# A change to a kernel

A Trainium2 kernel in raw Bass. Each change is traced through the code before it is run; then its result is given, and at the end why.

## The inputs

From the reference program:

~~~python
D_MODEL = 1024
BATCH = 1
SEQ = 256
DEPTH = 2
DEC_BATCH = 8
DEC_SEQ = 8
PAST_LEN = 256
PAGE_SIZE = 128
N_A_LAYERS = DEPTH // 2
N_B_LAYERS = DEPTH - N_A_LAYERS
A_HEADS = 8
A_DV = D_MODEL // A_HEADS
A_DK = A_DV // 2
A_HK = A_HEADS * A_DK
A_HV = A_HEADS * A_DV
A_PROJ = 2 * A_HK + 2 * A_HV + 2 * A_HEADS
MLSTM_CHUNK = 64
B_HEADS = 8
B_HD = D_MODEL // B_HEADS
B_HW = B_HEADS * B_HD
MOBA_BLOCK = 256
MOBA_TOPK = 3
PROMPT_Q_BLOCK = 16
D_FF = 2816
EPS = 1e-6
kernel_name = "yoco_mlstm_moba_macaron_step"
F32 = jnp.float32
_drawn_inputs = setup_inputs
def setup_inputs(seed: int = 0) -> dict:
    key = jax.random.key(seed)
    ks = jax.random.split(key, 24)
    n_pages = PAST_LEN // PAGE_SIZE
    n_pool = (DEC_BATCH * n_pages * 5) // 4
    nrm = jax.random.normal
    x_prompt = nrm(ks[0], (BATCH, SEQ, D_MODEL), F32)
    x_sample = nrm(ks[1], (DEC_BATCH, DEC_SEQ, D_MODEL), F32)
    state_c = 0.1 * nrm(ks[2], (N_A_LAYERS, DEC_BATCH, A_HEADS, A_DK, A_DV), F32)
    state_n = 0.1 * nrm(ks[3], (N_A_LAYERS, DEC_BATCH, A_HEADS, A_DK), F32)
    state_m = 0.5 * nrm(ks[4], (N_A_LAYERS, DEC_BATCH, A_HEADS), F32)
    cache_k = nrm(ks[5], (n_pool, PAGE_SIZE, B_HEADS, B_HD), F32)
    cache_v = nrm(ks[6], (n_pool, PAGE_SIZE, B_HEADS, B_HD), F32)
    page_table = jax.random.permutation(ks[7], n_pool)[:DEC_BATCH * n_pages].reshape(DEC_BATCH, n_pages).astype(jnp.int32)
    g_norm = 1.0 + 0.02 * nrm(ks[8], (DEPTH, 3, D_MODEL), F32)
    w_ffn_in = nrm(ks[9], (DEPTH, 2, D_MODEL, 2 * D_FF), F32) * D_MODEL ** -0.5
    w_ffn_out = nrm(ks[10], (DEPTH, 2, D_FF, D_MODEL), F32) * D_FF ** -0.5
    w_in_a = nrm(ks[11], (N_A_LAYERS, D_MODEL, A_PROJ), F32) * D_MODEL ** -0.5
    b_gate_a = jnp.concatenate([0.1 * nrm(ks[12], (N_A_LAYERS, A_HEADS), F32),
                                3.0 + 0.1 * nrm(ks[13], (N_A_LAYERS, A_HEADS), F32)], axis=-1)
    g_head_a = 1.0 + 0.02 * nrm(ks[14], (N_A_LAYERS, A_HV), F32)
    w_out_a = nrm(ks[15], (N_A_LAYERS, A_HV, D_MODEL), F32) * A_HV ** -0.5
    g_kv = 1.0 + 0.02 * nrm(ks[16], (D_MODEL,), F32)
    w_kv = nrm(ks[17], (D_MODEL, 2 * B_HW), F32) * D_MODEL ** -0.5
    w_q_b = nrm(ks[18], (N_B_LAYERS, D_MODEL, B_HW), F32) * D_MODEL ** -0.5
    w_out_b = nrm(ks[19], (N_B_LAYERS, B_HW, D_MODEL), F32) * B_HW ** -0.5
    g_final = 1.0 + 0.02 * nrm(ks[20], (D_MODEL,), F32)
    return {"x_prompt": x_prompt, "x_sample": x_sample, "state_c": state_c, "state_n": state_n,
            "state_m": state_m, "cache_k": cache_k, "cache_v": cache_v, "page_table": page_table,
            "g_norm": g_norm, "w_ffn_in": w_ffn_in, "w_ffn_out": w_ffn_out, "w_in_a": w_in_a,
            "b_gate_a": b_gate_a, "g_head_a": g_head_a, "w_out_a": w_out_a, "g_kv": g_kv,
            "w_kv": w_kv, "w_q_b": w_q_b, "w_out_b": w_out_b, "g_final": g_final}
def setup_inputs(seed=0):
    import zlib
    import numpy as np
    out = dict(_drawn_inputs(seed))
    spreads = {}
    factors = {'g_head_a': 5.491, 'g_kv': 8.074, 'g_final': 8.649}
    for name, (base, spread) in spreads.items():
        noise = np.random.default_rng([zlib.crc32(name.encode()), seed]).standard_normal(out[name].shape)
        drawn = base * np.exp(spread * noise) if base else spread * noise
        out[name] = __import__('jax').numpy.asarray(drawn.astype(out[name].dtype))
    for name, factor in factors.items():
        out[name] = (out[name] * factor).astype(out[name].dtype)
    return out
~~~

## The kernel

This version passes the check below. Parts that the changes do not touch are left out, as marked.

~~~python
from contextlib import ExitStack
import concourse.bass as bass
from concourse import mybir
D = 1024
KT = D // 128
TP, NB, TS = 256, 8, 8
NS = NB * TS
T = TP + NS
FF = 2816
FK = FF // 128
HALF = FK // 2
H = 8
# ... lines 13 to 15 left out
NPG = PAST // PAGE
# ... lines 17 to 28 left out
P_G, P_HEAD, P_BI, P_BF = 0, 64, 72, 73
P_COLS = 74
N_A0, N_A1, N_A2, N_KV, N_B0, N_B1, N_B2, N_FIN = range(8)
# ... lines 32 to 35 left out
        self.eng, self.sem, self.n = eng, sem, 0
# ... lines 37 to 40 left out
def trunk_program(nc, w_in, w_out, w_a, w_oa, w_kv, w_q, w_ob, w_gate, xp_in, con_in, row_in,
# ... lines 42 to 47 left out
    with ctx:
        def sb(name, shape, dt=f32, where=ctx):
            return where.enter_context(nc.sbuf_tensor(name, shape, dt))
        def sem(name):
            return ctx.enter_context(nc.semaphore(name))
# ... lines 53 to 62 left out
        norm_room = sb("norm_room", [128, 4 * T])
        sq_hi, sq_lo = norm_r[:, 2 * T:3 * T], norm_r[:, 3 * T:4 * T]
        diag = norm_room[:, 2 * T:2 * T + 384]
        root, sqsum = norm_room[:, 0:T], norm_room[:, T:2 * T]
        sq = norm_room[:, 2 * T:4 * T].rearrange("p (s t) -> p s t", s=2)
        work = sb("work", [128, 6 * T])
        with ExitStack() as own:
            hs = sb("hs", [128, KT, 128], f32r, own)
            sel = sb("sel", [128, H, 128], f32r, own)
        keys_room = sb("keys_room", [128, NPG * 1024])
        gate, up, act = (work[:, 2 * T * i:2 * T * i + 2 * T].rearrange("p (s t) -> p s t", s=2) for i in range(3))
        v_part = work[0:NS, 0:512]
        pp = work[:, 0:768].rearrange("p (s k) -> p s k", s=2)
        pt = work[:, 768:1536].rearrange("p (s k) -> p s k", s=2)
        v_tok = sb("v_tok", [128, 3, H, DV + 1])
        con = sb("con", [128, C_COLS])
        row_room = sb("row_room", [128, R_COLS])
        row = row_room[0:8, :]
        xp = sb("xp", [128, P_COLS + KT * T])
        par, x = xp[:, 0:P_COLS], xp[:, P_COLS:].rearrange("p (k t) -> p k t", k=KT)
# ... lines 83 to 88 left out
        with ExitStack() as ov:
            with ExitStack() as own:
# ... lines 91 to 94 left out
                kwm = sb("kwm", [NS, 2, 4, DK], f32, own)
                rows = sb("rows", [128, T + 2 * TS], f32, own)
# ... lines 97 to 133 left out
        rooms = [[page_k[:, 0:1024], page_k[:, 1024:2048]], [keys_room[:, 0:1024], keys_room[:, 1024:2048]],
                      [row_room[:, 0:1024], norm_room[:, 0:1024]]]
        for at in (PAIR, 3 * PAIR):
            rooms.append([split_room[:, at:at + 1024], split_room[:, at + 1024:at + 2048]])
        ident, ones = con[:, C_ID:C_ID + 128], ones_r[:, :].bitcast(f32)
        spread_ident = ident.rearrange("p (a x) -> p a x", a=4)[:, :, 0:2 * TS]
        bank = [ctx.enter_context(nc.psum_tensor(f"bank{i}", [128, 512], f32)) for i in range(8)]
        score_bank = (bank[5], bank[1])
        state_part = [b[:, at:at + DV + 1] for b, at in ((bank[7], 0), (bank[7], 129), (bank[2], 129), (bank[2], 258))]
# ... lines 143 to 176 left out
        sq_done = sem("squares_done")
        sum_done = sem("square_sum_done")
# ... lines 179 to 190 left out
        y_gained = sem("y_chunk_times_gain")
        y_turned = sem("y_tile_transposed")
        y_gained_last = sem("y_last_chunk_tile_times_gain")
        x_last = sem("x_last_chunk_tile_ready")
        sq_last = sem("last_squares_tile_done")
        tok_total = sem("token_totals_done")
        tok_factor = sem("token_factors_of_y_done")
        y_even = sem("y_part_scaled_by_vector")
        y_odd = sem("y_part_scaled_by_scalar")
        tok_first = sem("first_seven_token_totals")
        mo_done = sem("last_m_gathered")
        spread_set = sem("spread_zeros_set")
        cp_out_s = sem("prompt_state_stored")
        gates_mm = sem("gates_multiplied")
        wg_gained = sem("gate_weights_times_gain")
# ... lines 206 to 280 left out
        at = 0
        U_FFN[0] = at; at += FFN_UNITS
        U_A = at; at += QKV_UNITS + O_UNITS
        U_OA = at; at += 4
        U_FFN[1] = at; at += FFN_UNITS
        U_KV = at; at += 8
        U_FFN[2] = at; at += FFN_UNITS
        U_Q = at; at += 4
        U_OB = at; at += 4
        U_FFN[3] = at; at += FFN_UNITS
        U_END = at
# ... lines 292 to 300 left out
        P_FFN = [0, P_OA, P_KV + 4, P_OB]
        HALVES = {1: ((10, 0),), 2: ((10, 1),), 3: ((11, 0),), 4: ((11, 1),), 5: ((12, 0),), 6: ((12, 1),),
                  7: ((13, 0), (13, 1))}
# ... lines 304 to 321 stand in the diff
        def raw_piece(q):
            k, e = PIECES[q]
            return raw[:, 0, 256 * k:256 * e].rearrange("p (c k x) -> p c k x", c=2, k=e - k)
# ... lines 325 to 346 left out
        def _(sp):
# ... lines 348 to 356 left out
            def ffn(f):
# ... lines 358 to 377 left out
                with sp.Fori(0, (FK - RAW) // RAW) as i:
# ... lines 379 to 400 left out
            def page_of(c, j):
                at = NPG * (c % NB) + j
                page = sp.value_load(pages[0:1, at:at + 1], min_val=0, max_val=kc_in.shape[0] - 1)
# ... lines 404 to 438 left out
            for t in range(3):
                sp.wait_ge(y_even, t + 1)
                sp.wait_ge(y_odd, t + 1)
                if t < 2:
                    sp.dma_start(y_out[128 * t:128 * t + 128, :], raw[:, t, 0:D]).then_inc(s_y, 16)
# ... lines 444 to 451 left out
        def _(pe):
# ... lines 453 to 464 left out
            def split_at_kt(count):
                return lambda kt: pe.wait_ge(hl_done, count + kt + 1)
# ... lines 467 to 487 left out
            def units(u, p, first, end, **kw0):
                for k in range(first, end):
                    pair_unit(u + k, p + k, u + k, p + k, **(kw0 if k == first else {}))
            def units_to_x(u, p, xbase, first, end, h_wait=None, begun=0):
                for k in range(first, end):
                    pair_unit(u + k, p + k, u + k, p + k, h_wait if k == 0 else None,
                              added=xbase + 2 * k - 2 if k >= 2 else None, last_of_h=(k == end - 1),
                              begun=begun if k == 1 else 0)
            def total(j):
                if j == 0:
                    pe.wait_ge(sum_first, 1)
                    pe.wait_ge(ones_set, 1)
                    pe.matmul(bank[6][:, 0:T], ones, sqsum[:, :], start=True, stop=True).then_inc(ssq_done, 1)
# ... lines 501 to 506 left out
            def first_units():
                pe.wait_ge(warm_set, 1)
                def zeros(count):
                    for _ in range(count):
# ... lines 511 to 536 left out
            def ffn(f, h_wait, between, behind=None, values=0):
# ... lines 538 to 553 left out
                with pe.Fori(0, (FK - 4) // 2) as i:
# ... lines 555 to 557 left out
                def out_chunk(m, m_at, wait_hidden):
                    out = bank[4 + m_at % 2][:, 0:T]
                    if m_at >= 2:
                        pe.wait_ge(x_ready, m + (XB[f] - 1))
                    for part in range(2):
                        pe.wait_ge(lo_done, m * 2 + (u + FK + part + 1))
                        s = (u + FK + part) % 2
                        for kt in range(HALF):
                            g = part * HALF + kt
                            if wait_hidden:
                                pe.wait_ge(hid_lo, FK * f + g + 1)
                            mm = passes(out, w_hi[:, s, kt * 128:kt * 128 + 128],
                                        w_lo[:, s, kt * 128:kt * 128 + 128],
                                        f_hi[:, g, :], f_lo[:, g, :], g == 0, g == FK - 1)
                        mm.then_inc(unit_done, 1)
                if values:
                    pe.wait_ge(v_kept, 4 * values)
# ... lines 575 to 583 stand in the diff
                first, last = kt == 0, kt == KT - 1
                if t < 2:
                    tok = slice(128 * t, 128 * t + 128)
                    pe.matmul(out, h_hi[:, kt, tok], wh, start=first, stop=False)
                    pe.matmul(out, h_lo[:, kt, tok], wh, start=False, stop=False)
                    return pe.matmul(out, h_hi[:, kt, tok], wl, start=False, stop=last)
                pe.matmul(out, hs[:, kt, :], wh, start=first, stop=False)
                return pe.matmul(out, hs[:, kt, :], wl, start=False, stop=last)
# ... lines 592 to 614 left out
            def gates():
# ... lines 616 to 618 left out
                for kt in range(KT):
                    g = 32 * (kt % 4)
                    mm = pe.matmul(bank[7][g:g + 32, 0:T], wg[:, kt, :], x[:, kt, :], start=(kt < 4), stop=(kt >= 4),
                                   tile_position=(0, g), skip_group_check=True)
                mm.then_inc(gates_mm, 1)
            def turn_rows():
                pe.wait_ge(rows_a, 1)
                pe.wait_ge(rows_b, 3)
                for t in range(3):
                    w = 128 if t < 2 else NS
                    pe.transpose(bank[6][0:w, t * 128:t * 128 + 128], rows[:, t * 128:t * 128 + w], ident)
                for a in range(4):
                    at = TP + 2 * TS * a
                    mm = pe.matmul(bank[6][SLOT * a:SLOT * a + SLOT, 384:392], rows[:, at:at + SLOT],
                                   ident[:, 96:104], start=True, stop=True, skip_group_check=True)
# ... lines 634 to 640 left out
            def turn_keys(t):
# ... lines 642 to 645 left out
                w = 128 if t < 2 else NS
                for hp in range(HP):
                    mm = pe.transpose(bank[6 + t % 2][0:w, hp * 128:hp * 128 + 128],
                                      kT[:, hp, t * 128:t * 128 + w], ident)
# ... lines 650 to 668 left out
            def scores_of_two(h):
# ... lines 670 to 677 left out
                for keys, queries, at in ((slice(0, 128), slice(0, 256), 0), (slice(128, 256), slice(128, 256), 256),
                                          (slice(256, 384), slice(256, 320), 384)):
                    w = queries.stop - queries.start
                    for g in range(2):
                        r = slice(64 * g, 64 * g + 64)
                        mm = pe.matmul(score_bank[g][:, at:at + w], kT[r, hp, keys], qT[r, hp, queries],
                                       start=True, stop=True)
                mm.then_inc(head_s, 1)
            def head_outputs(h):
# ... lines 687 to 702 left out
                for a in range(4):
                    at = 384 + 2 * TS * a
# ... lines 705 to 710 left out
                if h % 2 == 0:
                    for t in range(2):
                        for a in range(4):
                            pe.matmul(bank[2][32 * a:32 * a + 32, 0:DV + 1], kw[:, t, h * 64 + 32 * a:h * 64 + 32 * a + 32],
                                      v_tok[:, t, h + a // 2, :], start=(t == 0), stop=(t == 1),
                                      skip_group_check=True)
# ... lines 717 to 724 left out
            def head_turn(h):
# ... lines 726 to 730 left out
                pe.matmul(bank[3][:, TP:T], ot[:, 2, :], spread_ident, start=True, stop=True).then_inc(ot_tr, 1)
# ... lines 732 to 823 left out
            def cache_scores(b, groups=(0, 1)):
# ... lines 825 to 830 left out
                for g in groups:
# ... lines 832 to 839 left out
                    else:
                        keys = raw[:, raw_of_cache(b) % RAW, :].rearrange("p (j h k) -> p j h k", j=NPG, h=H)
                        for k in range(QB):
                            mm = pe.matmul(out[SLOT * k:SLOT * k + SLOT, 0:PAST], q_spread[:, QB * g + k, b // 4, own],
                                           keys[:, :, QB * g + k, :], start=False, stop=(b % 4 == 3),
                                           skip_group_check=True)
# ... lines 846 to 859 left out
            def new_outputs(q):
                outs = outs_of(q)
                pe.wait_ge(sm_tc, 6 * q + 6)
                for h in range(H):
                    k, r = h % QB, 2 * (h // QB) + q
                    pe.matmul(outs[h // QB][SLOT * k:SLOT * k + SLOT, :],
                              p_new[:, r, SLOT * k:SLOT * k + SLOT], v_tok[:, 2, h, 0:DV],
                              start=(q > 0 or h < QB), stop=False, skip_group_check=True)
            def cache_outputs(b):
# ... lines 869 to 879 left out
                for g in range(2):
                    r = 2 * g + q
                    for pg in range(NPG):
                        for k in range(QB):
                            v = (QB * g + k) * 128
                            mm = pe.matmul(outs[g][SLOT * k:SLOT * k + SLOT, :],
                                           p_spread[:, pg, r, k, own], values[pg][:, v:v + 128],
                                           start=False, stop=(b % 4 == 3 and pg == 1), skip_group_check=True)
# ... lines 888 to 890 left out
            def turn_early_outputs():
                pe.wait_ge(sm_oc, 2)
                for g in range(2):
                    mm = pe.transpose(bank[4][:, g * 128:g * 128 + 128], o_rows[:, 2 * g, :], ident)
                mm.then_inc(sm_ot, 1)
            def turn_late_outputs(g):
# ... lines 897 to 902 left out
                pe.transpose(bank[5 - g][:, 0:128], o_rows[:, 2 * g + 1, :], ident).then_inc(sm_ot, 1)
# ... lines 904 to 970 left out
                pe.wait_ge(pr_lo, kt + 1)
                pe.wait_ge(sm_lo, kt // 4 + 2)
            units_to_x(U_OB, P_OB, 4 * KT, 0, 4, attended_at_kt)
            ffn(3, split_at_kt(7 * KT), None, lambda: total(5))
# ... lines 975 to 994 stand in the diff
            pe.wait_ge(sq_last, 1)
            token_total(0).then_inc(tok_total, 1)
            turn_y(0, 4, KT - 1)
            pe.wait_ge(y_gained_last, 1)
            turn_y(0, KT - 1, KT).then_inc(y_turned, 1)
            pe.wait_ge(sq_last, 2)
            pe.wait_ge(rcol_root, 1)
            token_total(1)
            token_total(2).then_inc(tok_total, 1)
# ... lines 1004 to 1010 stand in the diff
            def split(n, n_at, r_val):
                for part in range(2):
                    split_half(n, n_at, r_val, part)
            def split_half(n, n_at, r_val, part):
# ... lines 1015 to 1019 left out
                sc.activation(w_hi[:, n_at % 2, part * w:part * w + w],
                              raw[:, raw_of(n_at) % RAW, part * w:part * w + w], ACT.Copy).then_inc(hi_done, 1)
# ... lines 1022 to 1029 left out
            def square(j, m):
                c = KT * (j - 1) + m
                if c >= 2:
                    sc.wait_ge(sum_done, c - 1)
# ... lines 1034 to 1036 left out
                        sc.wait_ge(rcol_done, j // 2)
                sc.activation(sq[:, m % 2, :], x[:, m, :], ACT.Square).then_inc(sq_done, 1)
            def h_split(m, norm):
                sc.activation(h_hi[:, m, :], x[:, m, :], ACT.Copy,
                              scale=par[:, P_G + KT * norm + m:P_G + KT * norm + m + 1]).then_inc(hh_done, 1)
            def y_gain(m):
                sc.activation(x[:, m, :], x[:, m, :], ACT.Copy,
                              scale=par[:, P_G + KT * N_FIN + m:P_G + KT * N_FIN + m + 1]).then_inc(y_gained, 1)
            def root_of(j):
                if j >= 1:
                    sc.wait_ge(sum_done, KT * j)
                    sc.activation(sq_hi, sqsum, ACT.Copy).then_inc(tot_hi, 1)
                sc.wait_ge(ssq_done, j + 1)
                if j >= 1:
                    sc.wait_ge(rms_done, j)
                sc.activation(root[:, :], bank[6][:, 0:T], ACT.Sqrt, bias=epsc[:, 0:1], scale=1.0 / D
                              ).then_inc(root_done, 1)
            def hidden(f, k, k_at):
# ... lines 1055 to 1060 left out
                sc.activation(dst, up[:, k_at % 2, :], ACT.Copy).then_inc(hid_hi, 1)
            def ffn(f, j_out, norm, post, xbase):
                u = U_FFN[f]
                post()
                with sc.Fori(1 if f == 0 else 0, (FK - 2) // 4) as i:
# ... lines 1066 to 1082 left out
            for q, (a, e) in enumerate(PIECES):
# ... lines 1084 to 1087 left out
                sc.activation(piece(w_hi[:, 0, :], q), raw_piece(q), ACT.Copy
# ... lines 1089 to 1093 left out
            def first_post():
                half = PAIR // 2
                sc.wait_ge(w1_half, 16)
                sc.activation(w_hi[:, 1, 0:half], raw[:, 1, 0:half], ACT.Copy).then_inc(hi_done, 1)
                sc.wait_ge(loaded[1], 16)
                sc.activation(w_hi[:, 1, half:PAIR], raw[:, 1, half:PAIR], ACT.Copy).then_inc(hi_done, 1)
                for i in range(2):
                    sc.activation(sq_room[:, 4 * i:4 * i + 4, :], x[:, 4 * i:4 * i + 4, :], ACT.Square
# ... lines 1102 to 1113 left out
                for i in range(2):
                    sc.activation(sel[32 * i:32 * i + 8, :, :],
                                  ident[0:8, 0:8].unsqueeze(2).to_broadcast([8, H, 128]), ACT.Copy).then_inc(sel_done, 1)
            ffn(0, 1, N_A1, first_post, 0)
            def gather_samples(count):
                sc.wait_ge(hl_done, count)
                for i, part in enumerate((h_hi, h_lo)):
                    sc.activation(hs[:, :, 64 * i:64 * i + 64], part[:, :, TP:T].bitcast(f32), ACT.Copy
                                  ).then_inc(hs_done, 1)
            def keep_prompt_values(i):
                sc.wait_ge(rcol_done, i // 2 + 1)
                for t in range(2):
                    sc.wait_ge(v_mm, 2 * i + t + 1)
                    sc.activation(v_tok[:, t, 4 * (i % 2):4 * (i % 2) + 4, 0:DV],
                                  V_BANKS[i][t].rearrange("p (h d) -> p h d", h=4), ACT.Copy,
                                  scale=rcol[:, t:t + 1]).then_inc(v_kept, 1)
            def lower_sample_values(i):
# ... lines 1131 to 1133 left out
                sc.activation(v_part, V_BANKS[i][2][64:128, :], ACT.Copy, scale=rcol[64:128, 2:3]).then_inc(v_half, 1)
            def tanh(c):
                sc.wait_ge(o_kept, c + 1)
                sc.activation(og[:, c, :], og[:, c, :], ACT.Tanh, scale=0.5).then_inc(tanh_done, 1)
# ... lines 1138 to 1141 left out
            for g in range(1, 4):
                sc.activation(og[0:16, g, :], bank[7][32 * g:32 * g + 16, 0:T], ACT.Copy).then_inc(g_parts, 1)
# ... lines 1144 to 1146 left out
            chain.link(sc.activation(fa[:, :], fa[:, :], ACT.Exp, scale=-1.0))
# ... lines 1148 to 1152 left out
            sc.activation(neg[:, T:384], fa[:, TP:T], ACT.Exp).then_inc(rows_b, 1)
            sc.wait_ge(mt_done, 1)
            sc.activation(rows[96:104, 0:T], mt[:, :], ACT.Exp, scale=-1.0).then_inc(rows_b, 1)
            sc.wait_ge(aw_done, 2)
            sc.activation(rows[32:40, 0:T], g40[0:8, :], ACT.Exp).then_inc(rows_b, 1)
            sc.wait_ge(rows_b, 1)
            sc.activation(neg_hl[0:8, :], neg[:, :], ACT.Copy).then_inc(neg_hi, 1)
# ... lines 1160 to 1170 left out
            sc.activation(cols[:, 2, 96:104], bank[6][:, 384:392], ACT.Copy).then_inc(cols_done, 1)
# ... lines 1172 to 1181 left out
            def head_squares(h):
# ... lines 1183 to 1185 left out
                sc.activation(den[:, :].unsqueeze(2),
                              bank[6][:, 0:3 * (DV + 1)].rearrange("p (t d) -> p t d", t=3)[:, :, DV:DV + 1],
                              ACT.Square).then_inc(ssq_h, 1)
# ... lines 1189 to 1191 left out
            def prompt_state(h):
# ... lines 1193 to 1195 left out
                sc.activation(cpn[:, :], bank[2][:, 0:DV + 1], ACT.Copy).then_inc(cp_done, 1)
            def head_scale(h):
# ... lines 1198 to 1200 left out
                for t in range(3):
                    sc.activation(ot[:, t, :], bank[6][:, t * (DV + 1):t * (DV + 1) + DV], ACT.Copy,
                                  scale=scl[:, t:t + 1]).then_inc(ot_done, 1)
# ... lines 1204 to 1241 left out
            def resplit(norm, n, x_last, stage):
                for m in range(KT):
# ... lines 1244 to 1247 left out
                    if m == KT - 2:
                        sc.wait_ge(x_ready, x_last)
# ... lines 1250 to 1289 left out
            def prompt_copy(h):
# ... lines 1291 to 1293 left out
                sc.activation(pt[:, h % 2, :], bank[6][:, 0:384], ACT.Copy).then_inc(pr_tc, 1)
            def prompt_hi(h):
                sc.wait_ge(pr_o, h + 1)
                sc.activation(h_hi[:, h, 0:TP], out_bank(h)[:, 0:TP], ACT.Copy).then_inc(pr_hi, 1)
# ... lines 1298 to 1302 left out
            def sample_rows(r, out):
                sc.activation(o_rows[:, r, :], out, ACT.Copy, scale=sst[:, 2, r:r + 1]
                              ).then_inc(sm_oc, 1)
            def early_hi():
                sc.wait_ge(sm_ot, 1)
                sc.activation(h_hi[:, :, TP:TP + SLOT], bank[4][:, 0:256].rearrange("p (h x) -> p h x", h=H),
                              ACT.Copy).then_inc(sm_hi, 1)
            def late_hi(g):
                sc.wait_ge(sm_ot, g + 2)
                sc.activation(h_hi[:, 4 * g:4 * g + 4, TP + SLOT:T],
                              bank[5 - g][:, 0:128].rearrange("p (h x) -> p h x", h=QB),
                              ACT.Copy).then_inc(sm_hi, 1)
# ... lines 1315 to 1364 left out
            sc.activation(rcol[:, 0:1], epsc[:, :], ACT.Sqrt)
            sc.wait_ge(sum_done, KT * 5 + 7)
            sc.wait_ge(tok_first, 1)
            def last_squares(a, e, count):
                sc.wait_ge(x_last, count)
                sc.activation(sq[:, 0, a:e], x[:, KT - 1, a:e], ACT.Square).then_inc(sq_last, 1)
            def token_root(count, a, e):
                sc.wait_ge(tok_total, count)
                sc.activation(rcol[:, a:e], bank[6][:, 320 + a:320 + e], ACT.Sqrt, bias=epsc[:, 0:1], scale=1.0 / D
                              ).then_inc(rcol_root, 1)
            def y_upper(t, count):
                sc.wait_ge(tok_factor, count)
                sc.wait_ge(y_turned, t + 1)
                sc.activation(y_room(t, 1), y_turned_half(t, 1), ACT.Copy, scale=rcol[:, t:t + 1]).then_inc(y_odd, 1)
            last_squares(0, 128, 1)
            last_squares(128, T, 2)
            token_root(1, 0, 1)
            y_upper(0, 1)
            token_root(2, 1, 3)
            y_upper(1, 2)
            y_upper(2, 2)
        @block.vector
        def _(ve):
# ... lines 1388 to 1404 left out
            def h_lo_of(m, norm, count):
                ve.wait_ge(hh_done, count)
                ve.scalar_tensor_tensor(out=h_lo[:, m, :], in0=x[:, m, :],
                                        scalar=par[:, P_G + KT * norm + m:P_G + KT * norm + m + 1],
                                        in1=h_hi[:, m, :].bitcast(f32), op0=ALU.mult, op1=ALU.subtract
                                        ).then_inc(hl_done, 1)
            def sum_lo(j):
                ve.wait_ge(tot_hi, j)
                ve.tensor_tensor(sq_lo, sqsum, sq_hi.bitcast(f32), ALU.subtract).then_inc(tot_lo, 1)
# ... lines 1414 to 1417 left out
            def token_factors():
                parts = "p (t c) -> p t c"
                chain.link(ve.tensor_tensor(diag[:, 0:256].rearrange(parts, t=2), rms[:, 0:256].rearrange(parts, t=2),
                                            ident.unsqueeze(1).to_broadcast([128, 2, 128]), ALU.mult))
                chain.link(ve.tensor_tensor(diag[:, 256:384].rearrange(parts, t=2),
                                            rms[:, TP:T].unsqueeze(1).to_broadcast([128, 2, 64]),
                                            ident.rearrange(parts, t=2), ALU.mult))
# ... lines 1425 to 1452 left out
            def ffn(f, norm, hbase, post):
                u, p = U_FFN[f], P_FFN[f]
                post()
                with ve.Fori(1 if f == 0 else 0, (FK - 2) // 4) as i:
# ... lines 1457 to 1483 left out
            def first_post():
# ... lines 1485 to 1493 left out
                ve.tensor_tensor(sqsum[:, :], sq_room[:, 0, :], sq_room[:, 1, :], ALU.add).then_inc(sum_first, 1)
# ... lines 1495 to 1507 left out
                gain = par[:, P_G + KT * N_A1:P_G + KT * N_A1 + KT]
# ... lines 1509 to 1579 left out
            ve.tensor_copy(rows[0:8, 0:T], tmp[:, :]).then_inc(rows_a, 1)
            ve.wait_ge(mt_done, 1)
            ve.tensor_copy(mo[:, 0:1], mt[:, TP - 1:TP]).then_inc(mo_done, 1)
# ... lines 1583 to 1587 left out
            for half in range(2):
                last = neg[:, T:384].rearrange("k (a s t) -> k a s t", a=4, s=2)[:, :, half, TS - 1:TS]
# ... lines 1590 to 1799 left out
            def prompt_lo(h):
                ve.wait_ge(pr_hi, h + 1)
                ve.tensor_tensor(h_lo[:, h, 0:TP], out_bank(h)[:, 0:TP], h_hi[:, h, 0:TP].bitcast(f32),
# ... lines 1803 to 1825 left out
            def early_lo():
                ve.wait_ge(sm_hi, 1)
                ve.tensor_tensor(h_lo[:, :, TP:TP + SLOT], bank[4][:, 0:256].rearrange("p (h x) -> p h x", h=H),
                                 h_hi[:, :, TP:TP + SLOT].bitcast(f32), ALU.subtract).then_inc(sm_lo, 1)
            def late_lo(g):
                ve.wait_ge(sm_hi, g + 2)
                ve.tensor_tensor(h_lo[:, 4 * g:4 * g + 4, TP + SLOT:T],
                                 bank[5 - g][:, 0:128].rearrange("p (h x) -> p h x", h=QB),
                                 h_hi[:, 4 * g:4 * g + 4, TP + SLOT:T].bitcast(f32), ALU.subtract).then_inc(sm_lo, 1)
# ... lines 1835 to 1882 left out
                rms_of(5)
            def add_last(a, e):
                m = KT - 1
                ve.wait_ge(unit_done, U_FFN[3] + FK + 2 * m + 2)
                ve.scalar_tensor_tensor(out=x[:, m, a:e], in0=bank[4 + m % 2][:, a:e], scalar=0.5,
                                        in1=x[:, m, a:e], op0=ALU.mult, op1=ALU.add).then_inc(x_last, 1)
            def last_gain(a, e, count):
                ve.wait_ge(sq_last, count)
                ve.tensor_scalar(x[:, KT - 1, a:e], x[:, KT - 1, a:e],
                                 par[:, P_G + KT * N_FIN + KT - 1:P_G + KT * N_FIN + KT], None, ALU.mult
                                 ).then_inc(y_gained_last, 1)
            def token_factor(count, a, e):
                ve.wait_ge(rcol_root, count)
                ve.reciprocal(rcol[:, a:e], rcol[:, a:e]).then_inc(tok_factor, 1)
            def y_lower(t, count):
                ve.wait_ge(tok_factor, count)
                ve.wait_ge(y_turned, t + 1)
                ve.tensor_scalar(y_room(t, 0), y_turned_half(t, 0), rcol[:, t:t + 1], None, ALU.mult).then_inc(y_even, 1)
            ffn(3, None, 0, after_ob)
            add_last(0, 128)
            add_last(128, T)
            last_gain(0, 128, 1)
            last_gain(128, T, 2)
            token_factor(1, 0, 1)
            y_lower(0, 1)
            token_factor(2, 1, 3)
            y_lower(1, 2)
            y_lower(2, 2)
        @block.gpsimd
        def _(gp):
            def add_squares(j, count=KT):
                for m in range(count):
                    c = KT * (j - 1) + m
                    gp.wait_ge(sq_done, c + 1)
                    if m == 0:
                        gp.wait_ge(ssq_done, j)
                        gp.tensor_copy(sqsum[:, :], sq[:, m % 2, :]).then_inc(sum_done, 1)
                    else:
                        gp.wait_ge(sum_done, c)
                        gp.tensor_tensor(sqsum[:, :], sqsum[:, :], sq[:, m % 2, :], ALU.add).then_inc(sum_done, 1)
# ... lines 1923 to 1932 left out
            gp.memset(rows[:, T:T + 2 * TS], 1.0)
            gp.memset(rows[:, 0:T], 0.0).then_inc(zero_done, 1)
# ... lines 1935 to 1961 left out
            gp.wait_ge(unit_done, U_Q)
            gp.memset(q_spread[:, :, :, :], 0.0).then_inc(spread_set, 1)
            gp.memset(p_spread[:, :, :, :, :], 0.0).then_inc(spread_set, 1)
            gp.memset(p_new[:, :, :], 0.0).then_inc(spread_set, 1)
            add_squares(5)
            add_squares(6, KT - 1)
def _constants():
    import numpy as np
    con = np.zeros((128, C_COLS), np.float32)
    p = np.arange(128)[:, None]
    con[:, C_ID:C_ID + 128] = np.eye(128)
# ... lines 1973 to 1975 left out
    ts = np.arange(NS)[None, :]
    con[:, C_CAP + 384:C_CAP + 448] = np.where((p < NS) & (p // TS == ts // TS) & (p <= ts), 0.0, -BIG)
# ... lines 1978 to 1983 left out
    con[:, C_SL:C_SL + 2] = np.array(slopes()).reshape(2, QB).T[np.arange(128) // SLOT]
# ... lines 1985 to 1991 left out
    starts[TP::TS] = True
# ... lines 1993 to 1996 left out
def _pair_units(w, first, second):
    import numpy as np
    a = w.reshape(KT, 128, -1)
    out = np.empty((len(first), 128, 2, KT, 128), w.dtype)
    for u, (i, j) in enumerate(zip(first, second)):
        out[u, :, 0] = a[:, :, i:i + 128].transpose(1, 0, 2)
        out[u, :, 1] = a[:, :, j:j + 128].transpose(1, 0, 2)
    return out.reshape(len(first), 128, PAIR)
# ... lines 2005 to 2007 left out
def _value_units(w):
    import numpy as np
    a = w.reshape(2, 4, 128, 2, 512)
    return np.ascontiguousarray(a.transpose(3, 0, 2, 1, 4)).reshape(4, 128, PAIR)
def kernel(**inputs):
# ... lines 2013 to 2017 left out
    w_ffn_in = a["w_ffn_in"].reshape(4, D, 2 * FF)
    w_ffn_out = a["w_ffn_out"].reshape(4, FF, D)
# ... lines 2020 to 2023 left out
    g = w_in_a[:, 2 * HK + 2 * HV:].reshape(KT, 128, 2 * H).transpose(1, 0, 2)
    gate_w[:, :, 0:16] = g
    par = np.zeros((128, P_COLS), np.float32)
    gains = [a["g_norm"][0, 0], a["g_norm"][0, 1], a["g_norm"][0, 2], a["g_kv"],
             a["g_norm"][1, 0], a["g_norm"][1, 1], a["g_norm"][1, 2], a["g_final"]]
    for i, v in enumerate(gains):
        par[:, P_G + KT * i:P_G + KT * i + KT] = v.reshape(KT, 128).T
    par[:, P_HEAD:P_HEAD + H] = a["g_head_a"][0].reshape(H, DV).T
    par[0:8, P_BI] = a["b_gate_a"][0, 0:8]
    par[32:40, P_BF] = a["b_gate_a"][0, 8:16]
    con, row = _constants()
    row[:, R_M0 + TP:R_M0 + T] = np.repeat(a["state_m"][0].T, TS, axis=1)
    xs = np.concatenate([a["x_prompt"].reshape(TP, D), a["x_sample"].reshape(NS, D)])
    c0 = np.empty((H, 2, DK, 4, DV + 1), np.float32)
    c0[..., 0:DV] = a["state_c"][0].reshape(4, 2, H, DK, DV).transpose(2, 1, 3, 0, 4)
    c0[..., DV] = a["state_n"][0].reshape(4, 2, H, DK).transpose(2, 1, 3, 0)
    w_in_units = np.stack([_pair_units(w, [128 * i for i in range(FK)], [FF + 128 * i for i in range(FK)])
                           for w in w_ffn_in])
    first = w_in_units[0, 0].reshape(128, 2, KT, 128)
    w_in_units[0, 0] = np.concatenate([first[:, :, a:e].reshape(128, -1) for a, e in PIECES], axis=1)
    x_rows = xs.reshape(T, KT, 128).transpose(2, 1, 0).reshape(128, KT * T)
    n_pool = a["cache_k"].shape[0]
    arrays = {
        "w_in": w_in_units,
        "w_out": np.ascontiguousarray(w_ffn_out.reshape(4, 2, HALF, 128, KT, 128).transpose(0, 4, 1, 3, 2, 5)
                                      ).reshape(4, 2 * KT, 128, OUTU),
        "w_a": np.concatenate([_pair_units(w_in_a, f, [c + 128 for c in f]) for f in a_first[:1]]
# ... lines 2051 to 2053 left out
        "w_kv": np.concatenate([_plain_units(a["w_kv"][:, 0:H * 128]), _value_units(a["w_kv"][:, H * 128:])]),
# ... lines 2055 to 2057 left out
        "xp_in": np.concatenate([par, x_rows], axis=1),
        "con_in": con, "row_in": row,
        "c0_in": c0.reshape(H, 128, 4, DV + 1),
        "kc_in": np.ascontiguousarray(a["cache_k"].transpose(0, 3, 2, 1)).reshape(n_pool, 128, H * PAGE),
        "vc_in": np.ascontiguousarray(a["cache_v"]).reshape(n_pool, 128, H * 128),
        "pt_in": np.ascontiguousarray(a["page_table"].reshape(1, NB * NPG)),
    }
    outs = {"y_out": (T, D), "k_out": (128, H, T), "v_out": (128, 3, H, DV), "cp_out": (H, DK, DV + 1),
            "cs_out": (H, 128, 4, DV + 1), "m_out": (8, 1 + NB)}
    nc = bacc.Bacc("TRN2", target_bir_lowering=False, num_devices=1)
    args = {n: nc.dram_tensor(n, v.shape, mb.dt.from_np(v.dtype), kind="ExternalInput").ap()
            for n, v in arrays.items()}
    args |= {n: nc.dram_tensor(n, s, mb.dt.float32, kind="ExternalOutput").ap() for n, s in outs.items()}
    trunk_program(nc, **args)
    r = run(nc, [arrays], core_ids=[0]).results[0]
    y = r["y_out"]
    y = np.concatenate([y[:TP], y[TP:].reshape(2, NS, D // 2).transpose(1, 0, 2).reshape(NS, D)])
    k = r["k_out"].transpose(2, 1, 0)
    v = r["v_out"].transpose(1, 0, 2, 3).reshape(3 * 128, H, DV)
    cp = r["cp_out"].reshape(1, 1, H, DK, DV + 1)
    cs = r["cs_out"].reshape(H, 2, DK, 4, DV + 1).transpose(3, 1, 0, 2, 4).reshape(1, NB, H, DK, DV + 1)
    out = (y[:TP].reshape(1, TP, D), y[TP:].reshape(NB, TS, D),
           cp[..., 0:DV], cp[..., DV],
           r["m_out"][:, 0].reshape(1, 1, H), k[:TP].reshape(1, TP, H, 128), v[:TP].reshape(1, TP, H, 128),
           cs[..., 0:DV], cs[..., DV], r["m_out"][:, 1:].T.reshape(1, NB, H),
           k[TP:].reshape(NB, TS, H, 128), v[TP:T].reshape(NB, TS, H, 128))
    return tuple(np.ascontiguousarray(o) for o in out)
~~~

## The check

Each version is built for the chip and then run in the instruction-level simulator with its race detector on. The run must end, and the outputs must be finite and agree with the reference within bounds. A version can fail by a data race, a semaphore race, a deadlock, NaN or inf, wrong values, a read of memory that it has not written, or a refusal by the build. The simulator fills memory that was never written with NaN and refuses most reads of bytes that still belong to an earlier tile. The race detector takes semaphore waits and drains, with what follows from them, as order. Queue order serves between TensorE's matmuls and transposes, except in the row-tile case below; on another engine it does not order a compute instruction's write after an earlier compute instruction's read, whatever the distance. It also counts as data races, when nothing orders them, two engines on one PSUM bank and 32-partition quadrant, reads included; two matmuls from different row tiles of one tiling mode into one bank and quadrant; and two Pool instructions in which different Q7 cores both read or both write the same 16 partitions, the cores being counted from each operand's start partition. A wait on an engine's compute instruction covers its earlier compute instructions. Most reads of SBUF or PSUM bytes last written under another tensor's name are refused, padding included.

## Change 1, to the kernel above

~~~diff
--- before.py
+++ after.py
@@ -304,18 +304,20 @@
         XB = [0, 2 * KT, 3 * KT, 5 * KT]
         Y_BANKS = ((0, 1), (2, 3), (7, 4))
         def y_place(t, m):
-            if t < 2:
-                return bank[Y_BANKS[t][m // 4]][:, 128 * (m % 4):128 * (m % 4) + 128]
-            r, c = NS * (m // 4), 128 * (m % 2)
-            return bank[Y_BANKS[t][m // 2 % 2]][r:r + NS, c:c + 128]
+            return bank[Y_BANKS[t][m // 4]][:, 128 * (m % 4):128 * (m % 4) + 128]
+        def y_pair_place(m):
+            return bank[Y_BANKS[2][m // 2]][:, 128 * (m % 2):128 * (m % 2) + 128]
         def y_room(t, half):
             w = 512 if t < 2 else 256
             return raw[:, t, w * half:w * half + w]
         def y_turned_half(t, half):
             return bank[Y_BANKS[t][half]][:, 0:512 if t < 2 else 256]
-        def token_parts(at, t):
-            out, rows = bank[6][:, 320 + t:321 + t], norm_room[:, at + 128 * t:at + min(128 * t + 128, T)]
-            return [(out, rows)] if t < 2 else [(out[0:NS], rows), (out[NS:2 * NS], rows)]
+        def token_total_of(at, t):
+            if t < 2:
+                rows = norm_room[:, at + 128 * t:at + 128 * t + 128]
+            else:
+                rows = norm_room[:, at + TP:at + T].unsqueeze(1).to_broadcast([128, 2, NS])
+            return bank[6][:, 320 + t:321 + t], rows
         def piece(t, q):
             k, e = PIECES[q]
             return t.rearrange("p (c k x) -> p c k x", c=2, k=KT)[:, :, k:e, :]
@@ -575,9 +577,12 @@
                     pe.wait_ge(v_sum, 2 * values)
                 out_chunk(0, 0, True)
                 out_chunk(1, 1, False)
-                with pe.Fori(0, (KT - 2) // 2) as i:
+                unrolled = 2 if f == 3 else 0
+                with pe.Fori(0, (KT - 2 - unrolled) // 2) as i:
                     for j in (2, 3):
                         out_chunk(i * 2 + j, j, False)
+                for m in range(KT - unrolled, KT):
+                    out_chunk(m, m, False)
             def value_tile(s, kt, t, out):
                 w = (kt % 4) * 512
                 wh, wl = w_hi[:, s, w:w + 512], w_lo[:, s, w:w + 512]
@@ -975,20 +980,20 @@
             pe.wait_ge(sum_done, KT * 5 + 7)
             pe.wait_ge(root_done, 6)
             for t in range(3):
-                for out, squares in token_parts(T, t):
-                    mm = pe.matmul(out, squares, ones[:, 0:1], start=(t == 0), stop=False, skip_group_check=True)
+                out, squares = token_total_of(T, t)
+                mm = pe.matmul(out, squares, ones[:, 0:1], start=(t == 0), stop=False, skip_group_check=True)
             mm.then_inc(tok_first, 1)
             def turn_y(t, first, end):
                 for m in range(first, end):
-                    y = x[:, m, 128 * t:min(128 * t + 128, T)]
-                    if t == 2 and m >= 4:
-                        mm = pe.matmul(y_place(t, m), y, ident, start=True, stop=True, skip_group_check=True)
-                    else:
-                        mm = pe.transpose(y_place(t, m), y, ident)
+                    mm = pe.transpose(y_place(t, m), x[:, m, 128 * t:128 * t + 128], ident)
+                return mm
+            def turn_sample_y(first, end):
+                for m in range(first, end):
+                    mm = pe.transpose(y_pair_place(m), x[:, m:KT:KT // 2, TP:T], ident)
                 return mm
             def token_total(t):
-                for out, squares in token_parts(2 * T, t):
-                    mm = pe.matmul(out, squares, ones[:, 0:1], start=False, stop=True, skip_group_check=True)
+                out, squares = token_total_of(2 * T, t)
+                mm = pe.matmul(out, squares, ones[:, 0:1], start=False, stop=True, skip_group_check=True)
                 return mm
             pe.wait_ge(y_gained, KT - 1)
             turn_y(0, 0, 4)
@@ -1004,7 +1009,7 @@
             turn_y(1, 0, KT - 1)
             pe.wait_ge(y_gained_last, 2)
             turn_y(1, KT - 1, KT).then_inc(y_turned, 1)
-            turn_y(2, 0, KT).then_inc(y_turned, 1)
+            turn_sample_y(0, KT // 2).then_inc(y_turned, 1)
         @block.scalar
         def _(sc):
             chain = Chain(sc, s_act)
~~~

### Trace

1. The hunks in order.
 - Hunk 1 (304): `y_place` loses its sample branch. `y_pair_place(m)` gives a 128-row square in bank 7 or 4. `token_parts` becomes `token_total_of`, which for t=2 returns one stationary operand [128, 2, 64] with a zero step and one output, bank 6 column 322.
 - Hunk 2 (575): for f == 3 the output loop does two trips, and chunks 6 and 7 follow unrolled. It touches banks 4 and 5, `lo_done`, `x_ready` and `unit_done`.
 - Hunk 3 (975): the first token totals become three matmuls instead of four. `turn_y` always takes 128 tokens and `turn_sample_y` is new. `token_total` emits one matmul.
 - Hunk 4 (1004): `turn_sample_y(0, 4)` replaces `turn_y(2, 0, 8)` and carries the third `y_turned` increment.

2. Is the set of chunks intact in the output loop? For f = 0, 1, 2, `unrolled` is 0. The Fori runs range(0, 3) with chunks 2..7, and `range(KT - 0, KT)` is empty. For f = 3 the Fori runs 0 and 1: i=0 gives m=2, 3 and i=1 gives m=4, 5. Then m=6, 7 come from Python. Each chunk occurs once, in the old order.

3. Do banks, slots and waits agree for the unrolled chunks? `out_chunk(6, 6, False)` uses `bank[4 + 6 % 2]`, bank 4, and chunk 7 uses bank 5. In the old last trip j=2 gave bank 4 and j=3 gave bank 5. `m_at >= 2` holds, so the wait on `x_ready` is m + 39: 45 for chunk 6 and 46 for chunk 7, which are the old register values with XB[3] = 40. At f=3, 45 means the adds of chunks 0..4 are done. Chunk 4 was the last user of bank 4, so its reader is finished before chunk 6 begins. Chunk 7 waits for chunk 5 in the same way.

4. `lo_done` takes 12 + u + 22 + part + 1 for chunk 6, the same arithmetic. The slot `s = (u + FK + part) % 2` ignores m, and two units per chunk keep the parity. `mm.then_inc(unit_done, 1)` still fires twice per chunk. The reader `add_last` waits for `U_FFN[3] + FK + 2 * m + 2` with m=7, i.e. FK + 16: 8 chunks by 2 parts. That count is reached.

5. Do the first token totals keep their accumulation bits? The order is now t=0 with start=True on `bank[6][:, 320:321]`, then columns 321 and 322 with start=False. The Trainium skill's PSUM page says a first_mm clears the bits of the whole bank on the quadrants written. The t=0 output covers 128 partitions, so all four quadrants are cleared and columns 321 and 322 find their bits clear and overwrite. The t=2 output formerly came as rows 0..63 and 64..127 separately, and now comes as 128 rows in one write. Each quadrant × column is still first written once, and added to once by `token_total`.

6. Are the broadcast operand's values right? With at=T it reads `norm_room[:, T+256:T+320]`, the sample part of `sqsum`. Stationary column 64*c + s is token s for c=0 and c=1, so output rows 0..63 and 64..127 both receive the total of token s. That is what the two old matmuls wrote. With at=2T it reads norm_room columns 2T+256..2T+320, which is `sq[:, 0, 256:320]`, written by `last_squares(128, T, 2)`. `token_total(2)` stands after `pe.wait_ge(sq_last, 2)`, so the bytes are ordered. For t=0 and t=1 the slices are 0..127 and 128..255, as before.

7. Is such an operand legal? SBUF partitions come from dim 0, here 128 rows, and the later dims are steps 0 and 1 along the row, 128 columns in all. The moving operand is `ones[:, 0:1]`, unchanged, K is 128 on both sides, and the output is [128, 1]. A multi-dimensional moving operand already stands in the kernel (`spread_ident` into `bank[3][:, TP:T]`). No printed line of the unchanged kernel shows a multi-dimensional stationary. Whether the builder compares shapes by flattened size or dim by dim is not printed. The hardware form, start address plus step/count pairs, holds both patterns.

8. Bank 6 against the other engines: `token_root(1, 0, 1)` reads column 320 after `tok_total` 1, and PE writes again only after `rcol_root` 1. `token_root(2, 1, 3)` reads after `tok_total` 2, whose increment sits on the single last matmul returned by `token_total(2)`. Both accesses stay separated.

9. `turn_sample_y`, by hand. m=0: `x[:, 0:8:4, 256:320]` picks chunks 0 and 4, shape [128, 2, 64], and transposes to bank 7 columns 0..127, rows 0..63 from chunk 0 and rows 64..127 from chunk 4. m=1: chunks 1 and 5, bank 7 columns 128..255. m=2: chunks 2 and 6, `Y_BANKS[2][1]` = bank 4, columns 0..127. m=3: chunks 3 and 7, bank 4 columns 128..255. The old placement was row 64*(m//4), column 128*(m%2), bank (m//2)%2. Chunk 5 gave row 64, column 128, bank 7; chunk 6 gave row 64, column 0, bank 4. Every square agrees.

10. Does replacing the identity matmul with a transpose for the upper rows break anything? The operand is fp32, so the 2-byte pair rule does not apply. The output is a full 128 × 128 fp32 square starting at partition 0, with column tile 0, K=128 and `ident` 128 × 128. Nothing accumulates in banks 7 and 4 at this point, so cleared bits are harmless. The printed transpose with w=NS writes `[0:w]` rows, which makes `in_` the stationary operand, so 2*64 columns fit 128 output rows.

11. Who wrote x before these reads? Chunks 0..6 are scaled on ACT with `y_gained`, and PE waited for KT-1 = 7. Chunk 7 is scaled in two pieces with `y_gained_last`, and `pe.wait_ge(y_gained_last, 2)` stands before `turn_y(1, KT - 1, KT)`. The m=3 read of chunk 7, tokens 256..319, lies behind that wait.

12. Bank 4 had its last other reader in chunk 6's add, and bank 5 is chunk 7's. Chunk 6's add precedes its square and gain, hence `y_gained` 7. Bank 7 is not used by the printed lines of ffn(3)'s output part, and the write begins no earlier in the program than before. `y_lower(2, 2)` and `y_upper(2, 2)` wait for `y_turned` 3: tiles 0 and 1 give two, and the m=3 transpose gives the third. They read `[:, 0:256]` of banks 7 and 4, all written. The increment on the last PE instruction covers the earlier three.

13. Leftover names: no printed line calls `token_parts` or `turn_y(2, ...)`. `turn_y` with t < 2 never passes T. Lines 444 to 451 with the final store are left out, but the rows and columns of the y layout have not moved.

14. Weighing: loops, counts, banks and values all come out equal. The riskiest new access is the strided [128, 2, 64] read of x in `turn_sample_y`, closed for order by `pe.wait_ge(y_gained_last, 2)` and for placement by `y_pair_place`. What remains is a builder shape check on three-dimensional stationary operands, which no printed line decides. The forecast is a pass, with a build refusal as the main alternative.

Verdict before the run: it passes the check (chance of passing: 86 in 100).

### Result

The version was refused by the build.

~~~text
AssertionError: matmul: the stationary operand (lhsT) lowers to [[1280, 128], [0, 2], [1, 64]], which must be a [K, M] pattern with exactly one free dimension (got 3 dims including the partition dim); slice or rearrange lhsT so its free dims merge (the compiler back end: "RHS AP can only have one free dimension")
  line 2076, in kernel: trunk_program(nc, **args)
  line 453, in trunk_program: @block.tensor
  line 984, in _: mm = pe.matmul(out, squares, ones[:, 0:1], start=(t == 0), stop=False, skip_group_check=True)
~~~

## Why change 1 failed

Another version passed the same check. Against the failing version (the hunks that bear on the fault; 4 others are left out):

~~~diff
--- before.py
+++ after.py
@@ -71,6 +71,8 @@
             sel = sb("sel", [128, H, 128], f32r, own)
         keys_room = sb("keys_room", [128, NPG * 1024])
         gate, up, act = (work[:, 2 * T * i:2 * T * i + 2 * T].rearrange("p (s t) -> p s t", s=2) for i in range(3))
+        y_sample = keys_room[:, 0:KT * NS]
+        sample_squares = keys_room[:, KT * NS:KT * NS + 4 * NS].rearrange("p (c x) -> p c x", c=2)
         v_part = work[0:NS, 0:512]
         pp = work[:, 0:768].rearrange("p (s k) -> p s k", s=2)
         pt = work[:, 768:1536].rearrange("p (s k) -> p s k", s=2)
@@ -305,18 +308,17 @@
         Y_BANKS = ((0, 1), (2, 3), (7, 4))
         def y_place(t, m):
             return bank[Y_BANKS[t][m // 4]][:, 128 * (m % 4):128 * (m % 4) + 128]
-        def y_pair_place(m):
-            return bank[Y_BANKS[2][m // 2]][:, 128 * (m % 2):128 * (m % 2) + 128]
         def y_room(t, half):
             w = 512 if t < 2 else 256
             return raw[:, t, w * half:w * half + w]
         def y_turned_half(t, half):
             return bank[Y_BANKS[t][half]][:, 0:512 if t < 2 else 256]
-        def token_total_of(at, t):
-            if t < 2:
-                rows = norm_room[:, at + 128 * t:at + 128 * t + 128]
+        def token_total_of(last, t):
+            if t == 2:
+                rows = sample_squares[:, last, :]
             else:
-                rows = norm_room[:, at + TP:at + T].unsqueeze(1).to_broadcast([128, 2, NS])
+                at = T + T * last + 128 * t
+                rows = norm_room[:, at:at + 128]
             return bank[6][:, 320 + t:321 + t], rows
         def piece(t, q):
             k, e = PIECES[q]
@@ -989,27 +992,30 @@
                 return mm
             def turn_sample_y(first, end):
                 for m in range(first, end):
-                    mm = pe.transpose(y_pair_place(m), x[:, m:KT:KT // 2, TP:T], ident)
+                    mm = pe.transpose(bank[Y_BANKS[2][m // 2]][:, 128 * (m % 2):128 * (m % 2) + 128],
+                                      y_sample[:, 2 * NS * m:2 * NS * m + 2 * NS], ident)
                 return mm
             def token_total(t):
-                out, squares = token_total_of(2 * T, t)
+                out, squares = token_total_of(1, t)
                 mm = pe.matmul(out, squares, ones[:, 0:1], start=False, stop=True, skip_group_check=True)
                 return mm
-            pe.wait_ge(y_gained, KT - 1)
+            pe.wait_ge(y_gained, 2 * (KT - 1))
             turn_y(0, 0, 4)
             pe.wait_ge(sq_last, 1)
             token_total(0).then_inc(tok_total, 1)
             turn_y(0, 4, KT - 1)
             pe.wait_ge(y_gained_last, 1)
             turn_y(0, KT - 1, KT).then_inc(y_turned, 1)
-            pe.wait_ge(sq_last, 2)
+            pe.wait_ge(sq_last, 3)
             pe.wait_ge(rcol_root, 1)
             token_total(1)
             token_total(2).then_inc(tok_total, 1)
             turn_y(1, 0, KT - 1)
             pe.wait_ge(y_gained_last, 2)
             turn_y(1, KT - 1, KT).then_inc(y_turned, 1)
-            turn_sample_y(0, KT // 2).then_inc(y_turned, 1)
+            turn_sample_y(0, KT // 2 - 1)
+            pe.wait_ge(y_gained_last, 3)
+            turn_sample_y(KT // 2 - 1, KT // 2).then_inc(y_turned, 1)
         @block.scalar
         def _(sc):
             chain = Chain(sc, s_act)
@@ -1045,8 +1051,11 @@
                 sc.activation(h_hi[:, m, :], x[:, m, :], ACT.Copy,
                               scale=par[:, P_G + KT * norm + m:P_G + KT * norm + m + 1]).then_inc(hh_done, 1)
             def y_gain(m):
-                sc.activation(x[:, m, :], x[:, m, :], ACT.Copy,
-                              scale=par[:, P_G + KT * N_FIN + m:P_G + KT * N_FIN + m + 1]).then_inc(y_gained, 1)
+                gain = par[:, P_G + KT * N_FIN + m:P_G + KT * N_FIN + m + 1]
+                sc.activation(y_sample[:, NS * m:NS * m + NS], x[:, m, TP:T], ACT.Copy, scale=gain
+                              ).then_inc(y_gained, 1)
+                sc.wait_ge(sq_done, KT * 5 + m + 1)
+                sc.activation(x[:, m, 0:TP], x[:, m, 0:TP], ACT.Copy, scale=gain).then_inc(y_gained, 1)
             def root_of(j):
                 if j >= 1:
                     sc.wait_ge(sum_done, KT * j)
@@ -1373,6 +1382,11 @@
             def last_squares(a, e, count):
                 sc.wait_ge(x_last, count)
                 sc.activation(sq[:, 0, a:e], x[:, KT - 1, a:e], ACT.Square).then_inc(sq_last, 1)
+            def last_sample_squares(count):
+                sc.wait_ge(x_last, count)
+                sc.activation(sample_squares[:, 1, :].rearrange("p (c x) -> p c x", c=2),
+                              x[:, KT - 1, TP:T].unsqueeze(1).to_broadcast([128, 2, NS]), ACT.Square
+                              ).then_inc(sq_last, 1)
             def token_root(count, a, e):
                 sc.wait_ge(tok_total, count)
                 sc.activation(rcol[:, a:e], bank[6][:, 320 + a:320 + e], ACT.Sqrt, bias=epsc[:, 0:1], scale=1.0 / D
@@ -1891,9 +1906,9 @@
                 ve.wait_ge(unit_done, U_FFN[3] + FK + 2 * m + 2)
                 ve.scalar_tensor_tensor(out=x[:, m, a:e], in0=bank[4 + m % 2][:, a:e], scalar=0.5,
                                         in1=x[:, m, a:e], op0=ALU.mult, op1=ALU.add).then_inc(x_last, 1)
-            def last_gain(a, e, count):
+            def last_gain(out, a, e, count):
                 ve.wait_ge(sq_last, count)
-                ve.tensor_scalar(x[:, KT - 1, a:e], x[:, KT - 1, a:e],
+                ve.tensor_scalar(out, x[:, KT - 1, a:e],
                                  par[:, P_G + KT * N_FIN + KT - 1:P_G + KT * N_FIN + KT], None, ALU.mult
                                  ).then_inc(y_gained_last, 1)
             def token_factor(count, a, e):
@@ -1970,6 +1986,9 @@
             gp.memset(p_new[:, :, :], 0.0).then_inc(spread_set, 1)
             add_squares(5)
             add_squares(6, KT - 1)
+            gp.wait_ge(sum_done, KT * 5 + 7)
+            gp.tensor_copy(sample_squares[:, 0, :].rearrange("p (c x) -> p c x", c=2),
+                           sqsum[:, TP:T].unsqueeze(1).to_broadcast([128, 2, NS])).then_inc(sum_doubled, 1)
 def _constants():
     import numpy as np
     con = np.zeros((128, C_COLS), np.float32)
@@ -2076,7 +2095,7 @@
     trunk_program(nc, **args)
     r = run(nc, [arrays], core_ids=[0]).results[0]
     y = r["y_out"]
-    y = np.concatenate([y[:TP], y[TP:].reshape(2, NS, D // 2).transpose(1, 0, 2).reshape(NS, D)])
+    y = np.concatenate([y[:TP], y[TP:].reshape(2, NS, KT // 2, 128).transpose(1, 2, 0, 3).reshape(NS, D)])
     k = r["k_out"].transpose(2, 1, 0)
     v = r["v_out"].transpose(1, 0, 2, 3).reshape(3 * 128, H, DV)
     cp = r["cp_out"].reshape(1, 1, H, DK, DV + 1)
~~~

The build stops at the first token total for t=2. `token_total_of` returns `norm_room[:, at + TP:at + T].unsqueeze(1).to_broadcast([128, 2, NS])`, and `pe.matmul(out, squares, ones[:, 0:1], ...)` takes it as stationary operand. `norm_room` has rows of 4 * T = 1280 elements, so the operand is `[[1280, 128], [0, 2], [1, 64]]`. Steps 0 and 1 cannot merge, which leaves two free dimensions. The deciding rule comes from the message: lhsT must be [K, M] "with exactly one free dimension". The Trainium skill's SBUF page describes general operands with several later dims and states no such limit for lhsT.

A second place has the same form. `x[:, m:KT:KT // 2, TP:T]` has free dims [1280, 2] and [1, 64], since KT // 2 * T = 1280. The TensorE page gives a transpose as `in.T @ identity`, so this data stands where lhsT does. It would likely be refused too (not run).

The repair cures both. The Pool `tensor_copy` and `last_sample_squares` write the sample sums and squares twice, side by side, into `sample_squares`, and `rows = sample_squares[:, last, :]` is 128 contiguous columns. `y_gain` and `last_gain` put the scaled sample chunks side by side in `y_sample`, so each transpose reads one contiguous run. The pairs are now chunks 2m and 2m + 1, and the host reshape follows.

On a chip. The build refuses this version, so no program exists and nothing reaches a chip.

The trace in hindsight. Step 7 went wrong. It noticed that "No printed line of the unchanged kernel shows a multi-dimensional stationary", then leaned on `spread_ident`, which is a moving operand, and on "The hardware form, start address plus step/count pairs, holds both patterns". That the stationary side obeys the same rule was assumed. Step 14 kept a refusal only as the alternative.

The printed code gave the hint. For t=2 the removed `token_parts` gave two matmuls the same `rows`, into `out[0:NS]` and `out[NS:2 * NS]`, and every stationary slice visible, such as `hs[:, kt, :]`, has one free dimension. Lowering the new operands by hand gives free steps 0 and 1, and 1280 and 1, neither of which merges.

Step 10 repeated the slip: "2*64 columns fit 128 output rows" counts elements and ignores the pattern. Its reading that `in_` is the stationary operand should have raised the same question. No printed hunk of the passing version touches the loop split of steps 2 to 4.

To carry over. When a change merges matmuls or transposes by giving the stationary operand a broadcast or a strided multi-chunk slice, write out its lowered step/count pairs and check that the free dims merge into one. A legal moving operand of that form does not show that it is legal as lhsT.
